# Batched product of x with transposed y for 96 heads

A Trainium2 kernel in Tile, and a series of changes to it. Each change is traced through the code, then its result is given.

The kernel loads x and y in six groups of sixteen heads into fp32 SBUF slots, narrows them to bf16 on ScalarE, VectorE and GpSimd, and turns them with VectorE 32×32 transposes into `xTs` and `yTs`. `mix` lays x out over zeroed buffers so that one matmul serves two heads, and column 2q + u of `xT` is block q (eight output rows) of head u. TensorE produces 48 results, each as two four-bank halves in `pms[0]` and `pms[1]`, which are copied into reused slots and stored by sp. Result 44 (`SHARED`) is stored by pool instead, partly recomputed by `again` and stored by `rest`. `emit` derives waits from declared reads and writes of on-chip buffers, `all_products` carries TensorE's waits for the 48 results on `made`, `free0` and `free1`, and pool clears all semaphores at the end.

## The reference

~~~python
import numpy as np
def setup_inputs():
    batch, n_heads, seq_t, seq_s, channels = 8, 12, 512, 512, 64
    return {
        "x": np.random.randn(batch, n_heads, seq_t, channels).astype(np.float32),
        "y": np.random.randn(batch, n_heads, seq_s, channels).astype(np.float32),
    }
def reference(x: np.ndarray, y: np.ndarray) -> np.ndarray:
    return np.einsum('bhtc,bhsc->bhts', x, y).astype(np.float32)
import numpy as _np_drawn
_drawn = setup_inputs
def setup_inputs():
    _np_drawn.random.seed(105514959)
    return _drawn()
~~~

## The kernel

This version passes the check below.

~~~python
from contextlib import ExitStack
import concourse.bass as bass
import concourse.tile as tile
from concourse import bass_utils, mybir
from concourse._compat import with_exitstack
@with_exitstack
def kernel_body(
    ctx: ExitStack,
    tc: tile.TileContext,
    x: bass.AP,
    y: bass.AP,
    out: bass.AP,
):
    nc = tc.nc
    B, H, T, C = x.shape
    _, _, S, _ = y.shape
    P = 128
    G = 16
    Q = P // G
    R = T // Q
    NG = B * H // G
    NH = 2 * NG
    V = G // 4
    K = 8
    E = R // K
    D = 32
    SLOTS = 5
    N = K * S
    SINGLE = 2 * V
    SHARED = V * NH - V
    HELD = 6 * S
    LAST = (V * NH - SINGLE - 2) // 2 % 3 * 2
    fp32 = mybir.dt.float32
    bf16 = mybir.dt.bfloat16
    u32 = mybir.dt.uint32
    COPY = mybir.ActivationFunctionType.Copy
    assert C == 2 * D and S == T and R == 2 * D and Q * V == D
    assert N == R * C and NG > 2
    xf, yf, of = (a.rearrange("b h t c -> (b h t c)") for a in (x, y, out))
    xv, yv = (a.rearrange("(g p n) -> g p n", p=P, n=N) for a in (xf, yf))
    ov = of.rearrange("(o u h q n) -> o h q u n", u=2, h=V, q=Q * E, n=N)
    ow = of.rearrange("(o a j q n) -> o j q a n", a=4, j=2, q=Q * E, n=N)
    def buffer(name, width, dtype):
        return nc.alloc_sbuf_tensor(name, [P, width], dtype)[:, :]
    pairs = [buffer(f"pair{i}", 2 * N, fp32) for i in range(3)]
    slots = [p[:, j * N:(j + 1) * N] for p in pairs for j in range(2)]
    extra = slots[SLOTS]
    xks = [
        extra[:, :N // 2].bitcast(bf16) if i == 1 else buffer(f"xk{i}", R * C, bf16)
        for i in range(NG - 1)
    ]
    ybs = [
        [
            extra[:, (2 + h) * N // 4:(3 + h) * N // 4].bitcast(u32)
            if i == 1 else buffer(f"yb{h}{i}", R // 2 * D, u32)
            for i in range(NG - 1 + h)
        ]
        for h in range(2)
    ]
    xbs = [buffer(f"xb{half}", K * E * D, u32) for half in range(2)]
    xTs = [buffer(f"xT{i}", K * D * E, u32) for i in range(2)]
    yTs = [buffer(f"yT{i}", D * R // 2, u32) for i in range(2)]
    pms = [nc.alloc_psum_tensor(f"pm{i}", [P, 4, S], fp32)[:, :, :] for i in range(2)]
    engines = {"act": nc.scalar, "dve": nc.vector, "pool": nc.gpsimd, "pe": nc.tensor, "sp": nc.sync}
    sems, ticks, snaps, writer, readers = {}, {}, {}, {}, {}
    known, own = {e: {} for e in engines}, {e: {} for e in engines}
    def need(name, points, told=True):
        best = {}
        for p, v in points:
            if known[name].get(p, 0) < v:
                best[p] = max(best.get(p, 0), v)
        for p, v in list(best.items()):
            if any(snaps[q, w].get(p, 0) >= v for q, w in best.items() if q != p):
                del best[p]
        for p, v in best.items():
            if told:
                engines[name].wait_ge(sems[p], v)
            known[name][p] = v
            for q, w in snaps[p, v].items():
                known[name][q] = max(known[name].get(q, 0), w)
    def promise(name, reads, writes):
        points = [writer[r] for r in (*reads, *writes) if r in writer]
        points += [v for w in writes for v in readers.get(w, ())]
        if name == "pool" and name in ticks:
            points.append((name, ticks[name]))
        return points
    def record(name, p, step, reads, writes, queue=False):
        at = (p, ticks.get(p, 0) + step)
        ticks[p] = at[1]
        if not queue:
            own[name][p] = at[1]
        snaps[at] = {**known[name], **own[name], p: at[1]}
        for r in reads:
            readers.setdefault(r, []).append(at)
        for w in writes:
            writer[w], readers[w] = at, []
    def signal(p):
        if p not in sems:
            sems[p] = nc.alloc_semaphore(p)
        return sems[p]
    def emit(name, make, reads=(), writes=(), dma=None, by=None, step=1):
        need(name, promise(name, reads, writes))
        p = by or name
        if dma is not None:
            p, step = f"dma{dma}", 16
        make().then_inc(signal(p), step)
        record(name, p, step, reads, writes, dma is not None)
    loaded = {}
    places = [0, 1, 2, 3, 4, 0, 1, 2, 3, 4, 1, 3]
    alone = [0, 2, 4, 0, 1, 3, 2, 4]
    heads = [0, 2, 1, 3]
    held = [[("xk", 1)], [("yb", h, 1, ch) for h in range(2) for ch in range(2)]]
    in_front = ["dve", "pool", "dve", "act"]
    def copy(name, dst, src, reads, writes, by=None):
        emit(
            name,
            lambda: nc.scalar.activation(dst, src, COPY)
            if name == "act"
            else engines[name].tensor_copy(dst, src),
            reads,
            writes,
            by=by,
        )
    def both(*ids):
        return [("slot", i, pm) for i in ids for pm in range(2)]
    def place(ap, pattern):
        name = ap.tensor.name
        return mybir.PhysicalAccessPattern(
            ap=pattern, offset=ap.offset, dtype=ap.dtype, memref=name, memsetref=f"{name}_set"
        )
    def transfer(name, dst, src, to=None, of=None):
        to = to or dst.ap
        of = of or [src.ap[0], *[[1, 1]] * (len(to) - len(src.ap)), *src.ap[1:]]
        return engines[name].add_instruction(
            mybir.InstDMACopy(
                name=nc.get_next_instruction_name(),
                engine=engines[name].engine,
                ins=[place(src, of)],
                outs=[place(dst, to)],
                mode="Copy",
                cce_op=mybir.AluOpType.bypass,
                queue={"sp": "qSPDynamicHW", "pool": "qPoolDynamic"}[name],
            )
        )
    def load(n):
        i = loaded[n] = places[n]
        emit(
            "sp",
            lambda: nc.sync.dma_start(slots[i], (yv if n % 2 else xv)[n // 2]),
            writes=both(i),
            dma=i,
        )
    def compress(n):
        i = loaded.pop(n)
        g = n // 2
        if n % 2 == 0:
            xk = g % (NG - 1)
            copy("act", xks[xk], slots[i], both(i), [("xk", xk)])
            return
        ys = slots[i].rearrange("p (r c) -> p r c", c=C)
        for half in range(2):
            b = g % (NG - 1 + half)
            yv2 = ybs[half][b].bitcast(bf16).rearrange("p (j c w) -> p j w c", j=R // 2, w=2)
            for ch in range(2):
                copy(
                    in_front[2 * half + ch],
                    yv2[ch * 64:(ch + 1) * 64],
                    ys[half * 64:(half + 1) * 64, :, ch * D:(ch + 1) * D].rearrange(
                        "p (j w) c -> p j w c", w=2
                    ),
                    both(i),
                    [("yb", half, b, ch)],
                )
    def mix(i, name, part):
        g, half = divmod(i, 2)
        ch, u = divmod(part, 2)
        lo = half * 64 + u * D
        xk = g % (NG - 1)
        xv2 = xbs[half].bitcast(bf16).rearrange("p (k e c u) -> p k e c u", k=K, e=E, u=2)
        copy(
            name,
            xv2[part * D:(part + 1) * D, :, :, :, u],
            xks[xk].rearrange("p (e k c) -> p k e c", e=E, k=K)[lo:lo + D, :, :, ch * D:(ch + 1) * D],
            [("xk", xk)],
            [("xb", half, part)],
        )
    def transposes(i):
        g, half = divmod(i, 2)
        b = g % (NG - 1 + half)
        emit(
            "dve",
            lambda: nc.vector.transpose(
                xTs[half].rearrange("p (k r e) -> p k e r", k=K, e=E),
                xbs[half].rearrange("p (k e c) -> p k e c", k=K, e=E),
            ),
            [("xb", half, part) for part in range(4)],
            [("xT", half)],
        )
        emit(
            "dve",
            lambda: nc.vector.transpose(
                yTs[half].rearrange("p (r j) -> p j r", r=D),
                ybs[half][b].rearrange("p (j c) -> p j c", c=D),
            ),
            [("yb", half, b, ch) for ch in range(2)],
            [("yT", half)],
            by="made",
            step=V,
        )
    def products(half, h, k, apart=False):
        xT = xTs[half].bitcast(bf16).rearrange("p (k h m) -> p k h m", k=K, h=V)
        yT = yTs[half].bitcast(bf16)
        for j in range(4):
            for u in range(2 if apart else 1):
                last = nc.tensor.matmul(
                    pms[k // 4][u * 64:u * 64 + (64 if apart else P), j, :],
                    xT[:, k + j, h, u::2 if apart else 1], yT[:, h * S:(h + 1) * S],
                    start=True, stop=True,
                )
        return last
    def all_products():
        for p in range(2):
            nc.tensor.nop().then_inc(signal(f"free{p}"), 1)
        with nc.Fori(1, V * (NH - 2) + 1, 2 * V, engines=[nc.tensor.engine]) as first:
            for half in range(2):
                for j, h in enumerate(heads):
                    at = half * V + j
                    if j == 0:
                        nc.tensor.wait_ge(sems["made"], first + (half * V + V - 1))
                    for p in range(2):
                        nc.tensor.wait_ge(sems[f"free{p}"], first + at)
                        products(half, h, 4 * p).then_inc(signal("pe"), 1)
        for o in range(V * (NH - 2), V * NH):
            if o % V == 0:
                nc.tensor.wait_ge(sems["made"], o + V)
            for p in range(2):
                nc.tensor.wait_ge(sems[f"free{p}"], o + 1)
                products(o // V % 2, heads[o % V], 4 * p, o == SHARED).then_inc(signal("pe"), 1)
    def shares(o, s):
        to, mine = ov[o // V, heads[o % V]], slots[s]
        w = N - HELD
        for p, n, k, lo, hi in (
            (32, 32, 8, 0, N), (96, 32, 8, 0, N), (0, 20, 5, 0, w), (20, 12, 3, 0, N), (64, 32, 8, 0, N), (0, 16, 4, w, N)
        ):
            q, u = p % 64, p // 64
            dst, src = to[q:q + n, u, lo:hi], mine[p:p + n, lo:hi]
            dims = [[N * n // k, k], [N, n // k], [1, hi - lo]]
            emit("pool", lambda: transfer("pool", dst, src, dims), reads=both(s), dma="pool")
    def again():
        half, h = SHARED // V % 2, heads[SHARED % V]
        xT = xTs[half].bitcast(bf16).rearrange("p (k h m) -> p k h m", k=K, h=V)
        yT = yTs[half].bitcast(bf16)
        for c in range(2, -1, -1):
            for j in range(2):
                last = nc.tensor.matmul(
                    pms[0][:4 * c + 4, j, :], xT[:, 2 * c + 2 + j, h, 32 - 8 * c:40:2], yT[:, h * S:(h + 1) * S],
                    start=True, stop=True,
                )
        return last
    def rest():
        half, part = SHARED // V % 2, HELD // 3
        to, mine = ov[SHARED // V, heads[SHARED % V]], xks[0][:12].bitcast(fp32)[:, :part]
        emit("pe", again, [("xT", half), ("yT", half)], [("pm", 0)])
        copy("dve", mine.rearrange("p (r s) -> p r s", s=S), pms[0][:12, :2], [("pm", 0)], [("xk", 0)])
        for i in range(4):
            dst, src = to[16 + i, 0, N - HELD:], mine[i::4]
            emit(
                "sp", lambda: transfer("sp", dst, src, [[part, 3], [1, part]], list(src.ap)),
                reads=[("xk", 0)], dma=LAST,
            )
    def store(o):
        i, j = divmod(o, V)
        if o == SHARED:
            shares(o, (o - SINGLE) // 2 % 3 * 2)
        elif o == SHARED + 1:
            s = (o - SINGLE) // 2 % 3 * 2 + 1
            emit("sp", lambda: nc.sync.dma_start(ov[i, heads[j]], slots[s]), reads=both(s), dma=s)
        elif o < SINGLE:
            s = alone[o]
            emit("sp", lambda: nc.sync.dma_start(ov[i, heads[j]], slots[s]), reads=both(s), dma=s)
        elif o % 2:
            n = (o - SINGLE) // 2 % 3
            emit(
                "sp", lambda: transfer("sp", ow[i, heads[j - 1]], pairs[n]),
                reads=both(2 * n, 2 * n + 1), dma=2 * n,
            )
    def result(o):
        s = alone[o] if o < SINGLE else (o - SINGLE) // 2 % 3 * 2 + o % 2
        ot = slots[s].rearrange("p (r s) -> p r s", s=S)
        for k in range(0, K, 4):
            pm = k // 4
            half = o // V % 2
            reads, writes = [("xT", half), ("yT", half)], [("pm", pm)]
            signal("pe")
            need("pe", promise("pe", reads, writes), told=False)
            record("pe", "pe", 1, reads, writes)
            copy(
                "dve" if o == V * NH - 1 else "act", ot[:, k:k + 4, :], pms[pm],
                [("pm", pm)], [("slot", s, pm), *(held[pm] if s == SLOTS else ())], by=f"free{pm}",
            )
        store(o)
    def prepare(i):
        if i < NH:
            transposes(i)
        if i + 1 < NH:
            for part in range(4):
                mix(i + 1, "dve", part)
    with tc.tile_critical():
        for n in range(SLOTS):
            load(n)
    tc.close()
    tc.compile()
    for p in range(2):
        ticks[f"free{p}"] = 1
    for half, name in enumerate(("dve", "pool")):
        emit(
            name,
            lambda: engines[name].memset(xbs[half], 0.0),
            writes=[("xb", half, part) for part in range(4)],
        )
    for n in range(2 * NG):
        if n == 11:
            result(3)
        compress(n)
        mix(n // 4, "pool", n % 4)
        if n == 4:
            transposes(0)
        if n < 5:
            load(n + SLOTS)
        elif n in (6, 8):
            load(n // 2 + 7)
        if n > 7 and n < 11:
            result(n - 8)
        if n == 9:
            transposes(1)
    prepare(2)
    for o in range(V, V * NH):
        result(o)
        if o % V == V - 1:
            prepare(o // V + 2)
    all_products()
    rest()
    emit("sp", nc.sync.nop)
    last = f"dma{LAST}"
    late = ["dmapool", last]
    others = [p for p in sems if p not in late]
    need("pool", [(p, ticks[p]) for p in others])
    for p in others:
        nc.gpsimd.sem_clear(sems[p])
    for p in late:
        need("pool", [(p, ticks[p])])
        nc.gpsimd.sem_clear(sems[p])
_INS = ['x', 'y']
_OUTS = [((8, 12, 512, 512), 'float32')]
def kernel(**inputs):
    import numpy as _np
    import concourse.bacc as _bacc
    import concourse.tile as _tile
    from concourse import mybir as _mybir
    from concourse.bass_utils import run_bass_kernel_spmd as _run
    nc = _bacc.Bacc("TRN2", target_bir_lowering=False, num_devices=1)
    arrays, args = {}, []
    for name in _INS:
        a = _np.ascontiguousarray(inputs[name])
        if a.dtype.kind in "iu":
            a = a.astype(_np.int64)
        arrays[f"in_{name}_dram"] = a
        args.append(nc.dram_tensor(f"in_{name}_dram", a.shape, _mybir.dt.from_np(a.dtype), kind="ExternalInput").ap())
    for i, (shape, dtype) in enumerate(_OUTS):
        dt = _mybir.dt.from_np(_np.dtype(dtype))
        args.append(nc.dram_tensor(f"out_{i}_dram", shape, dt, kind="ExternalOutput").ap())
    with _tile.TileContext(nc) as tc:
        kernel_body(tc, *args)
    r = _run(nc, [arrays], core_ids=[0])
    got = tuple(r.results[0][f"out_{i}_dram"] for i in range(len(_OUTS)))
    return got[0]
~~~

## The check

Each version is built for the chip and then run in the instruction-level simulator with its race detector on. The run must end, and the outputs must be finite and agree with the reference within bounds. A version can fail by a data race (a PSUM bank conflict among them), a semaphore race, a deadlock, NaN or inf, wrong values, a read of memory that it has not written, or a refusal by the build. The simulator fills memory that was never written with NaN and refuses most reads of bytes that still belong to an earlier tile. Tile gives a tile its slot at its first write; tiles of one tag take their slots in the order in which the code first writes them, while other ready work may be reordered; a deadlock over slots is found when the kernel is built.

## Change 1, to the kernel above

~~~diff
--- before.py
+++ after.py
@@ -28,8 +28,6 @@
     N = K * S
     SINGLE = 2 * V
     SHARED = V * NH - V
-    HELD = 6 * S
-    LAST = (V * NH - SINGLE - 2) // 2 % 3 * 2
     fp32 = mybir.dt.float32
     bf16 = mybir.dt.bfloat16
     u32 = mybir.dt.uint32
@@ -238,35 +236,32 @@
                 products(o // V % 2, heads[o % V], 4 * p, o == SHARED).then_inc(signal("pe"), 1)
     def shares(o, s):
         to, mine = ov[o // V, heads[o % V]], slots[s]
-        w = N - HELD
-        for p, n, k, lo, hi in (
-            (32, 32, 8, 0, N), (96, 32, 8, 0, N), (0, 20, 5, 0, w), (20, 12, 3, 0, N), (64, 32, 8, 0, N), (0, 16, 4, w, N)
-        ):
+        for p, n, k in ((32, 32, 8), (96, 32, 8), (0, 16, 4), (16, 1, 1), (20, 12, 3), (64, 32, 8)):
             q, u = p % 64, p // 64
-            dst, src = to[q:q + n, u, lo:hi], mine[p:p + n, lo:hi]
-            dims = [[N * n // k, k], [N, n // k], [1, hi - lo]]
+            dst, src = to[q:q + n, u], mine[p:p + n]
+            dims = [[N * n // k, k], [N, n // k], [1, N]]
             emit("pool", lambda: transfer("pool", dst, src, dims), reads=both(s), dma="pool")
     def again():
         half, h = SHARED // V % 2, heads[SHARED % V]
         xT = xTs[half].bitcast(bf16).rearrange("p (k h m) -> p k h m", k=K, h=V)
         yT = yTs[half].bitcast(bf16)
-        for c in range(2, -1, -1):
+        for c in range(3, -1, -1):
             for j in range(2):
                 last = nc.tensor.matmul(
-                    pms[0][:4 * c + 4, j, :], xT[:, 2 * c + 2 + j, h, 32 - 8 * c:40:2], yT[:, h * S:(h + 1) * S],
+                    pms[0][:4 * c + 4, j, :], xT[:, 2 * c + j, h, 32 - 8 * c:40:2], yT[:, h * S:(h + 1) * S],
                     start=True, stop=True,
                 )
         return last
     def rest():
-        half, part = SHARED // V % 2, HELD // 3
-        to, mine = ov[SHARED // V, heads[SHARED % V]], xks[0][:12].bitcast(fp32)[:, :part]
+        half, part = SHARED // V % 2, N // 4
+        to, mine = ov[SHARED // V, heads[SHARED % V]], xks[0][:16].bitcast(fp32)[:, :part]
         emit("pe", again, [("xT", half), ("yT", half)], [("pm", 0)])
-        copy("dve", mine.rearrange("p (r s) -> p r s", s=S), pms[0][:12, :2], [("pm", 0)], [("xk", 0)])
-        for i in range(4):
-            dst, src = to[16 + i, 0, N - HELD:], mine[i::4]
+        copy("dve", mine.rearrange("p (r s) -> p r s", s=S), pms[0][:16, :2], [("pm", 0)], [("xk", 0)])
+        for i in range(1, 4):
+            dst, src = to[8 + i // 2, i % 2], mine[i::4]
             emit(
-                "sp", lambda: transfer("sp", dst, src, [[part, 3], [1, part]], list(src.ap)),
-                reads=[("xk", 0)], dma=LAST,
+                "sp", lambda: transfer("sp", dst, src, [[part, 4], [1, part]], list(src.ap)),
+                reads=[("xk", 0)], dma="few",
             )
     def store(o):
         i, j = divmod(o, V)
@@ -341,15 +336,13 @@
     all_products()
     rest()
     emit("sp", nc.sync.nop)
-    last = f"dma{LAST}"
-    late = ["dmapool", last]
-    others = [p for p in sems if p not in late]
+    last = f"dma{(V * NH - SINGLE - 2) // 2 % 3 * 2}"
+    others = [p for p in sems if p != last]
     need("pool", [(p, ticks[p]) for p in others])
     for p in others:
         nc.gpsimd.sem_clear(sems[p])
-    for p in late:
-        need("pool", [(p, ticks[p])])
-        nc.gpsimd.sem_clear(sems[p])
+    need("pool", [(last, ticks[last])])
+    nc.gpsimd.sem_clear(sems[last])
 _INS = ['x', 'y']
 _OUTS = [((8, 12, 512, 512), 'float32')]
 def kernel(**inputs):
~~~

The change stores slot partitions 0–16 and 20–127 of the `SHARED` result whole from `shares`, and has `again` and `rest` recompute and store the remaining three rows under a new semaphore `dmafew`. Two things are to be checked: whether the last surviving matmul into each row of `pms[0]` holds the intended row and `k`, and whether `to[8 + i // 2, i % 2]` names the output rows `shares` leaves out.

In `again`, `c` runs 3, 2, 1, 0, and each matmul writes `pms[0][:4 * c + 4, j, :]` from columns `32 - 8 * c:40:2`, which are 4c + 4 even columns, all u = 0. The Trainium skill's TensorE page states that matmuls complete in program order, so rows 4c to 4c + 3 keep the pass of their own `c`. Row 4c + i holds q = 16 + i and k = 2c + j, and the first place holds.

Result 44 is computed with `apart`, so slot partition p is q = p % 64, u = p // 64. `shares` leaves out partitions 17, 18 and 19, which are q = 17 to 19 at u = 0. `to[8 + i // 2, i % 2]` names (8, 1), (9, 0) and (9, 1).

Row (8, 1) is slot partition 72, inside the `(64, 32, 8)` transfer, the sixth on `dmapool`. The sp store declares only `reads=[("xk", 0)]`, so it waits for the dve copy and never for `dmapool`. Two queues write one output row unordered. Rows 17 to 19 at u = 0 are also never stored, which the check of the outputs after the run would show.

Verdict: it fails with a data race.

Result: the version failed with a data race.

~~~text
RaceCondition: Single-core race (core 0)
WRITE(out_0_dram) without proper synchronization with prior op WRITE(out_0_dram) that updates dmapool to 96, but this WRITE only waited on dmapool >= 0. Both are SDMA packets (numbered per (queue, engine) ring, over the whole run, in the order their producers registered them): prior is packets on SWDGE queue 0 (qPoolDynamic) engines 7,8,9,10,11,12,13,14 (#5 on engine 0); current is packets on HWDGE queue of SP (qSPDynamicHW) engines 0,1,2,3 (#40 on engine 0): different DMA queues, and nothing but a waited semaphore orders packets across queues. Remedy: wait the earlier DMA's semaphore before i [cut]
[cut]
~~~

## Change 2, to the kernel above

~~~diff
--- before.py
+++ after.py
@@ -28,8 +28,6 @@
     N = K * S
     SINGLE = 2 * V
     SHARED = V * NH - V
-    HELD = 6 * S
-    LAST = (V * NH - SINGLE - 2) // 2 % 3 * 2
     fp32 = mybir.dt.float32
     bf16 = mybir.dt.bfloat16
     u32 = mybir.dt.uint32
@@ -207,21 +205,19 @@
             by="made",
             step=V,
         )
-    def products(half, h, k, apart=False):
+    def products(half, h, k):
         xT = xTs[half].bitcast(bf16).rearrange("p (k h m) -> p k h m", k=K, h=V)
         yT = yTs[half].bitcast(bf16)
         for j in range(4):
-            for u in range(2 if apart else 1):
-                last = nc.tensor.matmul(
-                    pms[k // 4][u * 64:u * 64 + (64 if apart else P), j, :],
-                    xT[:, k + j, h, u::2 if apart else 1], yT[:, h * S:(h + 1) * S],
-                    start=True, stop=True,
-                )
+            last = nc.tensor.matmul(
+                pms[k // 4][:, j, :], xT[:, k + j, h, :], yT[:, h * S:(h + 1) * S],
+                start=True, stop=True,
+            )
         return last
     def all_products():
         for p in range(2):
             nc.tensor.nop().then_inc(signal(f"free{p}"), 1)
-        with nc.Fori(1, V * (NH - 2) + 1, 2 * V, engines=[nc.tensor.engine]) as first:
+        with nc.Fori(1, V * NH + 1, 2 * V, engines=[nc.tensor.engine]) as first:
             for half in range(2):
                 for j, h in enumerate(heads):
                     at = half * V + j
@@ -230,43 +226,37 @@
                     for p in range(2):
                         nc.tensor.wait_ge(sems[f"free{p}"], first + at)
                         products(half, h, 4 * p).then_inc(signal("pe"), 1)
-        for o in range(V * (NH - 2), V * NH):
-            if o % V == 0:
-                nc.tensor.wait_ge(sems["made"], o + V)
-            for p in range(2):
-                nc.tensor.wait_ge(sems[f"free{p}"], o + 1)
-                products(o // V % 2, heads[o % V], 4 * p, o == SHARED).then_inc(signal("pe"), 1)
     def shares(o, s):
         to, mine = ov[o // V, heads[o % V]], slots[s]
-        w = N - HELD
-        for p, n, k, lo, hi in (
-            (32, 32, 8, 0, N), (96, 32, 8, 0, N), (0, 20, 5, 0, w), (20, 12, 3, 0, N), (64, 32, 8, 0, N), (0, 16, 4, w, N)
-        ):
-            q, u = p % 64, p // 64
-            dst, src = to[q:q + n, u, lo:hi], mine[p:p + n, lo:hi]
-            dims = [[N * n // k, k], [N, n // k], [1, hi - lo]]
+        step, line = to.ap[0][0], to.ap[1][0]
+        for p, n, k in ((32, 32, 8), (96, 32, 8), (0, 16, 4), (16, 1, 1), (20, 12, 3), (64, 32, 8)):
+            dst, src = to[p // 2:(p + n + 1) // 2], mine[p:p + n]
+            if n > 1:
+                dims = [[step, n], [1, N]]
+            else:
+                dims=[[step,1],[1,N]]
             emit("pool", lambda: transfer("pool", dst, src, dims), reads=both(s), dma="pool")
     def again():
         half, h = SHARED // V % 2, heads[SHARED % V]
         xT = xTs[half].bitcast(bf16).rearrange("p (k h m) -> p k h m", k=K, h=V)
         yT = yTs[half].bitcast(bf16)
-        for c in range(2, -1, -1):
+        for c in range(3, -1, -1):
             for j in range(2):
                 last = nc.tensor.matmul(
-                    pms[0][:4 * c + 4, j, :], xT[:, 2 * c + 2 + j, h, 32 - 8 * c:40:2], yT[:, h * S:(h + 1) * S],
+                    pms[0][:4 * c + 4, j, :], xT[:, 2 * c + j, h, 16 - 4 * c:20], yT[:, h * S:(h + 1) * S],
                     start=True, stop=True,
                 )
         return last
     def rest():
-        half, part = SHARED // V % 2, HELD // 3
-        to, mine = ov[SHARED // V, heads[SHARED % V]], xks[0][:12].bitcast(fp32)[:, :part]
+        half, part = SHARED // V % 2, N // 4
+        to, mine = ov[SHARED // V, heads[SHARED % V]], xks[0][:16].bitcast(fp32)[:, :part]
         emit("pe", again, [("xT", half), ("yT", half)], [("pm", 0)])
-        copy("dve", mine.rearrange("p (r s) -> p r s", s=S), pms[0][:12, :2], [("pm", 0)], [("xk", 0)])
-        for i in range(4):
-            dst, src = to[16 + i, 0, N - HELD:], mine[i::4]
+        copy("dve", mine.rearrange("p (r s) -> p r s", s=S), pms[0][:16, :2], [("pm", 0)], [("xk", 0)])
+        for i in range(1, 4):
+            dst, src = to[8 + i // 2, i % 2], mine[i::4]
             emit(
-                "sp", lambda: transfer("sp", dst, src, [[part, 3], [1, part]], list(src.ap)),
-                reads=[("xk", 0)], dma=LAST,
+                "sp", lambda: transfer("sp", dst, src, [[part, 4], [1, part]], list(src.ap)),
+                reads=[("xk", 0)], dma="few",
             )
     def store(o):
         i, j = divmod(o, V)
@@ -341,15 +331,13 @@
     all_products()
     rest()
     emit("sp", nc.sync.nop)
-    last = f"dma{LAST}"
-    late = ["dmapool", last]
-    others = [p for p in sems if p not in late]
+    last = f"dma{(V * NH - SINGLE - 2) // 2 % 3 * 2}"
+    others = [p for p in sems if p != last]
     need("pool", [(p, ticks[p]) for p in others])
     for p in others:
         nc.gpsimd.sem_clear(sems[p])
-    for p in late:
-        need("pool", [(p, ticks[p])])
-        nc.gpsimd.sem_clear(sems[p])
+    need("pool", [(last, ticks[last])])
+    nc.gpsimd.sem_clear(sems[last])
 _INS = ['x', 'y']
 _OUTS = [((8, 12, 512, 512), 'float32')]
 def kernel(**inputs):
~~~

The change drops the `apart` product layout, runs every product inside the `Fori` loop, and rewrites the addressing of `shares`, `again` and `rest` for the plain partition order. Two things are to be checked: whether the loop's waits on `made`, `free0` and `free1` match their counts through the final iteration, and whether `[[step, n], [1, N]]` in `shares` sends each slot partition to its own row and `u` of `to`.

`Fori(1, V * NH + 1, 2 * V)` gives `first` the values 1, 9, up to 41: six trips of eight results. The last trip awaits `made` at 44 and 48, and twelve `transposes` calls add 4 each. `free0` and `free1` are awaited up to 48, met by one `nop` and the copies of results 0 to 46. The first place holds.

`to` is [64, 2, 4096] and `step` is 4096, the distance between neighbouring q at one u. Without `apart`, slot partition p belongs to q = p // 2, u = p % 2, but `[[step, n], [1, N]]` walks n values of q at u = 0. The third transfer, `(0, 16, 4)`, therefore writes q = 0 to 15. The fourth, `(16, 1, 1)`, starts at `to[8]` and writes q = 8, u = 0 again.

Both declare only `reads=both(s)`, so nothing waits on `dmapool` between them. The third puts one row on each of sixteen engines, and the fourth spreads its row over all sixteen. The Trainium skill's DMA page gives no order across engines, so the writes race. Most u = 1 rows are also unwritten, but this overlap comes first.

Verdict: it fails with a data race.

Result: the version failed with a data race.

~~~text
RaceCondition: Single-core race (core 0)
WRITE(out_0_dram) without proper synchronization with prior op WRITE(out_0_dram) that updates dmapool to 48, but this WRITE only waited on dmapool >= 0. Both are SDMA packets (numbered per (queue, engine) ring, over the whole run, in the order their producers registered them): prior is packets on SWDGE queue 0 (qPoolDynamic) engines 0,1,2,3,4,5,6,7,8,9,10,11,12,13,14,15 (#2 on engine 0); current is packets on SWDGE queue 0 (qPoolDynamic) engines 0,1,2,3,4,5,6,7,8,9,10,11,12,13,14,15 (#3 on engine 0): the two DMAs spray these bytes over their engines differently (or the simulator does not know  [cut]
[cut]
~~~

## Change 3, to the kernel above

~~~diff
--- before.py
+++ after.py
@@ -28,8 +28,6 @@
     N = K * S
     SINGLE = 2 * V
     SHARED = V * NH - V
-    HELD = 6 * S
-    LAST = (V * NH - SINGLE - 2) // 2 % 3 * 2
     fp32 = mybir.dt.float32
     bf16 = mybir.dt.bfloat16
     u32 = mybir.dt.uint32
@@ -207,21 +205,19 @@
             by="made",
             step=V,
         )
-    def products(half, h, k, apart=False):
+    def products(half, h, k):
         xT = xTs[half].bitcast(bf16).rearrange("p (k h m) -> p k h m", k=K, h=V)
         yT = yTs[half].bitcast(bf16)
         for j in range(4):
-            for u in range(2 if apart else 1):
-                last = nc.tensor.matmul(
-                    pms[k // 4][u * 64:u * 64 + (64 if apart else P), j, :],
-                    xT[:, k + j, h, u::2 if apart else 1], yT[:, h * S:(h + 1) * S],
-                    start=True, stop=True,
-                )
+            last = nc.tensor.matmul(
+                pms[k // 4][:, j, :], xT[:, k + j, h, :], yT[:, h * S:(h + 1) * S],
+                start=True, stop=True,
+            )
         return last
     def all_products():
         for p in range(2):
             nc.tensor.nop().then_inc(signal(f"free{p}"), 1)
-        with nc.Fori(1, V * (NH - 2) + 1, 2 * V, engines=[nc.tensor.engine]) as first:
+        with nc.Fori(1, V * NH + 1, 2 * V, engines=[nc.tensor.engine]) as first:
             for half in range(2):
                 for j, h in enumerate(heads):
                     at = half * V + j
@@ -230,48 +226,28 @@
                     for p in range(2):
                         nc.tensor.wait_ge(sems[f"free{p}"], first + at)
                         products(half, h, 4 * p).then_inc(signal("pe"), 1)
-        for o in range(V * (NH - 2), V * NH):
-            if o % V == 0:
-                nc.tensor.wait_ge(sems["made"], o + V)
-            for p in range(2):
-                nc.tensor.wait_ge(sems[f"free{p}"], o + 1)
-                products(o // V % 2, heads[o % V], 4 * p, o == SHARED).then_inc(signal("pe"), 1)
-    def shares(o, s):
+    def halves(o, s):
         to, mine = ov[o // V, heads[o % V]], slots[s]
-        w = N - HELD
-        for p, n, k, lo, hi in (
-            (32, 32, 8, 0, N), (96, 32, 8, 0, N), (0, 20, 5, 0, w), (20, 12, 3, 0, N), (64, 32, 8, 0, N), (0, 16, 4, w, N)
-        ):
-            q, u = p % 64, p // 64
-            dst, src = to[q:q + n, u, lo:hi], mine[p:p + n, lo:hi]
-            dims = [[N * n // k, k], [N, n // k], [1, hi - lo]]
-            emit("pool", lambda: transfer("pool", dst, src, dims), reads=both(s), dma="pool")
-    def again():
-        half, h = SHARED // V % 2, heads[SHARED % V]
-        xT = xTs[half].bitcast(bf16).rearrange("p (k h m) -> p k h m", k=K, h=V)
-        yT = yTs[half].bitcast(bf16)
-        for c in range(2, -1, -1):
-            for j in range(2):
-                last = nc.tensor.matmul(
-                    pms[0][:4 * c + 4, j, :], xT[:, 2 * c + 2 + j, h, 32 - 8 * c:40:2], yT[:, h * S:(h + 1) * S],
-                    start=True, stop=True,
+        mid, step = N // 2, to.ap[0][0]
+        emit("sp", lambda: nc.sync.dma_start(to[:, :, :mid], mine[:, :mid]), reads=both(s), dma=s)
+        for b in range(2):
+            for u in range(2):
+                for p, n, k in ((32 * b, 8, 4), (32 * b + 16, 1, 1), (32 * b + 20, 6, 3), (32 * b + 64, 16, 8)):
+                    dst = to[p // 2:p // 2 + n, u, mid:]
+                    src = mine[p + u:p + u + 2 * n - 1:2, mid:]
+                    dims = [[step * n // k, k], [step, n // k], dst.ap[-1]]
+                    emit("pool", lambda: transfer("pool", dst, src, dims), reads=[("slot", s, 1)], dma="pool")
+                p = 32 * b + 18 + u
+                dst, src = to[p // 2:p // 2 + 1, u, mid:], mine[p:p + 1, mid:]
+                four = [[mid // 4, 4], [1, mid // 4]]
+                emit(
+                    "sp", lambda: transfer("sp", dst, src, [dst.ap[0], *four], [src.ap[0], *four]),
+                    reads=[("slot", s, 1)], dma="few",
                 )
-        return last
-    def rest():
-        half, part = SHARED // V % 2, HELD // 3
-        to, mine = ov[SHARED // V, heads[SHARED % V]], xks[0][:12].bitcast(fp32)[:, :part]
-        emit("pe", again, [("xT", half), ("yT", half)], [("pm", 0)])
-        copy("dve", mine.rearrange("p (r s) -> p r s", s=S), pms[0][:12, :2], [("pm", 0)], [("xk", 0)])
-        for i in range(4):
-            dst, src = to[16 + i, 0, N - HELD:], mine[i::4]
-            emit(
-                "sp", lambda: transfer("sp", dst, src, [[part, 3], [1, part]], list(src.ap)),
-                reads=[("xk", 0)], dma=LAST,
-            )
     def store(o):
         i, j = divmod(o, V)
         if o == SHARED:
-            shares(o, (o - SINGLE) // 2 % 3 * 2)
+            halves(o, (o - SINGLE) // 2 % 3 * 2)
         elif o == SHARED + 1:
             s = (o - SINGLE) // 2 % 3 * 2 + 1
             emit("sp", lambda: nc.sync.dma_start(ov[i, heads[j]], slots[s]), reads=both(s), dma=s)
@@ -338,18 +314,15 @@
         result(o)
         if o % V == V - 1:
             prepare(o // V + 2)
+    emit("sp", nc.sync.nop)
     all_products()
-    rest()
-    emit("sp", nc.sync.nop)
-    last = f"dma{LAST}"
-    late = ["dmapool", last]
-    others = [p for p in sems if p not in late]
+    last = f"dma{(V * NH - SINGLE - 2) // 2 % 3 * 2}"
+    others = [p for p in sems if p != last]
     need("pool", [(p, ticks[p]) for p in others])
     for p in others:
         nc.gpsimd.sem_clear(sems[p])
-    for p in late:
-        need("pool", [(p, ticks[p])])
-        nc.gpsimd.sem_clear(sems[p])
+    need("pool", [(last, ticks[last])])
+    nc.gpsimd.sem_clear(sems[last])
 _INS = ['x', 'y']
 _OUTS = [((8, 12, 512, 512), 'float32')]
 def kernel(**inputs):
~~~

The change replaces `shares`, `again` and `rest` with `halves`, which stores the `SHARED` slot's first half by one transfer and its second half by strided ones, and puts all products in the loop. Two things are to be checked: whether the `pool` and `sp` transfers together cover each second-half row exactly once at its place, and whether waiting on `("slot", s, 1)` alone orders them after the copy they read.

Without `apart`, slot partition p holds q = p // 2, u = p % 2, and `mid` is 2048. Each pool transfer reads partitions p + u, p + u + 2 and so on, and writes q = p // 2 onward at the same u, n rows 4096 apart. For `b` = 0 the q ranges are 0–7, 8, 10–15 and 32–47; for `b` = 1 they are 16–23, 24, 26–31 and 48–63. The sp transfers add q = 9 and 25 at each u. That makes 4 × (31 + 1) = 128 half rows, each written once. The first-half store covers columns 0–2047 only, so no bytes meet.

Result 44 copies `pms[1]` into `ot[:, 4:8, :]`, columns 2048–4095, under `("slot", 0, 1)`. That copy raises `free1` to 46 on completion: one `nop` plus 45 results. Pool waits for it, and sp has already waited in the first-half store. Results 45 to 47 go to slots 1, 2 and 3, so nothing overwrites slot 0.

The loop's last waits, 48 on `made`, `free0` and `free1`, are reached. Pool awaits `dmapool` at 256 and `dmafew` at 64 before clearing.

Verdict: it passes the check.

Result: the version passed the check.

## Change 4, to the kernel above

~~~diff
--- before.py
+++ after.py
@@ -28,8 +28,6 @@
     N = K * S
     SINGLE = 2 * V
     SHARED = V * NH - V
-    HELD = 6 * S
-    LAST = (V * NH - SINGLE - 2) // 2 % 3 * 2
     fp32 = mybir.dt.float32
     bf16 = mybir.dt.bfloat16
     u32 = mybir.dt.uint32
@@ -238,35 +236,32 @@
                 products(o // V % 2, heads[o % V], 4 * p, o == SHARED).then_inc(signal("pe"), 1)
     def shares(o, s):
         to, mine = ov[o // V, heads[o % V]], slots[s]
-        w = N - HELD
-        for p, n, k, lo, hi in (
-            (32, 32, 8, 0, N), (96, 32, 8, 0, N), (0, 20, 5, 0, w), (20, 12, 3, 0, N), (64, 32, 8, 0, N), (0, 16, 4, w, N)
-        ):
+        for p, n, k in ((32, 32, 8), (96, 32, 8), (0, 16, 4), (16, 1, 1), (20, 12, 3), (64, 32, 8)):
             q, u = p % 64, p // 64
-            dst, src = to[q:q + n, u, lo:hi], mine[p:p + n, lo:hi]
-            dims = [[N * n // k, k], [N, n // k], [1, hi - lo]]
+            dst, src = to[q:q + n, u], mine[p:p + n]
+            dims = [[N * n // k, k], [N, n // k], [1, N]]
             emit("pool", lambda: transfer("pool", dst, src, dims), reads=both(s), dma="pool")
     def again():
         half, h = SHARED // V % 2, heads[SHARED % V]
         xT = xTs[half].bitcast(bf16).rearrange("p (k h m) -> p k h m", k=K, h=V)
         yT = yTs[half].bitcast(bf16)
-        for c in range(2, -1, -1):
+        for c in range(3, -1, -1):
             for j in range(2):
                 last = nc.tensor.matmul(
-                    pms[0][:4 * c + 4, j, :], xT[:, 2 * c + 2 + j, h, 32 - 8 * c:40:2], yT[:, h * S:(h + 1) * S],
+                    pms[0][:4 * c + 4, j, :], xT[:, 2 * c + j, h, 32 - 8 * c:40:2], yT[:, h * S:(h + 1) * S],
                     start=True, stop=True,
                 )
         return last
     def rest():
-        half, part = SHARED // V % 2, HELD // 3
-        to, mine = ov[SHARED // V, heads[SHARED % V]], xks[0][:12].bitcast(fp32)[:, :part]
+        half, part = SHARED // V % 2, N // 4
+        to, mine = ov[SHARED // V, heads[SHARED % V]], xks[0][:16].bitcast(fp32)[:, :part]
         emit("pe", again, [("xT", half), ("yT", half)], [("pm", 0)])
-        copy("dve", mine.rearrange("p (r s) -> p r s", s=S), pms[0][:12, :2], [("pm", 0)], [("xk", 0)])
-        for i in range(4):
-            dst, src = to[16 + i, 0, N - HELD:], mine[i::4]
+        copy("dve", mine.rearrange("p (r s) -> p r s", s=S), pms[0][:16, :2], [("pm", 0)], [("xk", 0)])
+        for i in range(1, 4):
+            dst, src = to[16 + i, 0], mine[i::4]
             emit(
-                "sp", lambda: transfer("sp", dst, src, [[part, 3], [1, part]], list(src.ap)),
-                reads=[("xk", 0)], dma=LAST,
+                "sp", lambda: transfer("sp", dst, src, [[part, 4], [1, part]], list(src.ap)),
+                reads=[("xk", 0)], dma="few",
             )
     def store(o):
         i, j = divmod(o, V)
@@ -341,15 +336,13 @@
     all_products()
     rest()
     emit("sp", nc.sync.nop)
-    last = f"dma{LAST}"
-    late = ["dmapool", last]
-    others = [p for p in sems if p not in late]
+    last = f"dma{(V * NH - SINGLE - 2) // 2 % 3 * 2}"
+    others = [p for p in sems if p != last]
     need("pool", [(p, ticks[p]) for p in others])
     for p in others:
         nc.gpsimd.sem_clear(sems[p])
-    for p in late:
-        need("pool", [(p, ticks[p])])
-        nc.gpsimd.sem_clear(sems[p])
+    need("pool", [(last, ticks[last])])
+    nc.gpsimd.sem_clear(sems[last])
 _INS = ['x', 'y']
 _OUTS = [((8, 12, 512, 512), 'float32')]
 def kernel(**inputs):
~~~

The change stores whole rows of the `SHARED` result from `shares` except partitions 17–19, which `again` recomputes in four column groups and `rest` stores under `dmafew`. Two things are to be checked: whether `mine[i::4]` holds, in order, the four quarters of the row at `to[16 + i, 0]`, and whether every semaphore, `dmafew` and `dmapool` included, has reached its final count before `pool` clears it.

In `again`, row 4c + i of `pms[0]` is last written by the pass of its own `c`, because `c` descends and matmuls complete in program order. Its column is 32 - 8c + 2(4c + i) = 32 + 2i, so it holds q = 16 + i, u = 0, k = 2c + j. The dve copy puts two values of k, 1024 elements, on each of sixteen partitions. `mine[i::4]` takes partitions i, 4 + i, 8 + i and 12 + i, which are k = 0–1, 2–3, 4–5 and 6–7. `[[part, 4], [1, part]]` lays them in that order along `to[16 + i, 0]`. With `apart`, slot partitions 17–19 are q = 17–19 at u = 0, exactly those `shares` omits, so no row is written twice.

Six transfers bring `dmapool` to 96 and three bring `dmafew` to 48. No engine waits on either earlier, so no snapshot lets `need` drop them. One `need` call precedes every `sem_clear`; it covers the `again` increment on `pe`, the copy on `dve` and the sp `nop` behind the last store. The remaining semaphore, `dma2`, is awaited at its final 176 before its own clear.

Verdict: it passes the check.

Result: the version passed the check.

## Change 5, on top of change 4

~~~diff
--- before.py
+++ after.py
@@ -28,6 +28,7 @@
     N = K * S
     SINGLE = 2 * V
     SHARED = V * NH - V
+    LAST = (V * NH - SINGLE - 2) // 2 % 3 * 2
     fp32 = mybir.dt.float32
     bf16 = mybir.dt.bfloat16
     u32 = mybir.dt.uint32
@@ -261,7 +262,7 @@
             dst, src = to[16 + i, 0], mine[i::4]
             emit(
                 "sp", lambda: transfer("sp", dst, src, [[part, 4], [1, part]], list(src.ap)),
-                reads=[("xk", 0)], dma="few",
+                reads=[("xk", 0)], dma=LAST,
             )
     def store(o):
         i, j = divmod(o, V)
@@ -336,13 +337,15 @@
     all_products()
     rest()
     emit("sp", nc.sync.nop)
-    last = f"dma{(V * NH - SINGLE - 2) // 2 % 3 * 2}"
-    others = [p for p in sems if p != last]
+    last = f"dma{LAST}"
+    late = ["dmapool", last]
+    others = [p for p in sems if p not in late]
     need("pool", [(p, ticks[p]) for p in others])
     for p in others:
         nc.gpsimd.sem_clear(sems[p])
-    need("pool", [(last, ticks[last])])
-    nc.gpsimd.sem_clear(sems[last])
+    for p in late:
+        need("pool", [(p, ticks[p])])
+        nc.gpsimd.sem_clear(sems[p])
 _INS = ['x', 'y']
 _OUTS = [((8, 12, 512, 512), 'float32')]
 def kernel(**inputs):
~~~

The change moves the stores in `rest` from `dmafew` onto the semaphore of index `LAST`, and has `pool` wait for and clear `dmapool` and that semaphore after all others. Two things are to be checked: whether any wait on the shared semaphore needs a count that overlapping stores could fill early, and whether no engine still waits on or increments a semaphore in `others` once `pool` clears it.

`LAST` is 38 // 2 % 3 * 2 = 2, so the stores of `rest` now count on `dma2`. In the version it starts from, `dma2` ends at 176: two loads, two single stores and seven pair stores at 16 each. The seventh pair store, of results 46 and 47, can overlap the three new stores, which bring the total to 224. The Trainium skill's DMA page warns that overlapping DMAs on one semaphore fill each other's counts. The copies of results 46 and 47 into slots 2 and 3 need `dma2` at 160, and the seventh store is issued only after both copies, behind `free0` and `free1` at 49. The only later wait is pool's for 224, the full sum, so no partial count decides anything.

One `need` call awaits all of `others` before the first `sem_clear`. `pe` reaches 97 with `again`, the dve copy in `rest` follows it, and the sp `nop` stands behind the wait on `dve` ahead of the three new stores. Every engine but pool has then passed its waits. DMAs still in flight increment only `dmapool` and `dma2`, which are awaited at 96 and 224 before their clears.

Verdict: it passes the check.

Result: the version passed the check.
